# A change to a kernel

A Trainium2 kernel in Tile. Each change is traced through the code before it is run; then its result is given, and at the end why.

## The inputs

From the reference program:

~~~python
D_MODEL = 2048
BATCH = 1
SEQ = 512
DEPTH = 1
MEM_LEN = 256
EPS = 1e-6
NEG = -1e30
BIG = 1e30
NSA_HEADS = 8
NSA_KV_HEADS = 2
NSA_GROUP = NSA_HEADS // NSA_KV_HEADS
NSA_DK = 128
NSA_DV = 128
CMP_LEN = 32
CMP_STRIDE = 16
CMP_HIDDEN = 256
SEL_BLOCK = 64
SEL_TOP = 16
WINDOW = 512
NSA_QBLOCK = 64
GLA_HEADS = 4
GLA_DK = 128
GLA_DV = 256
GLA_GATE_RANK = 16
GLA_GATE_NORM = 16.0
GLA_CHUNK = 64
D_MIX = NSA_HEADS * NSA_DV + GLA_HEADS * GLA_DV
MEM_HEADS = 4
MEM_DH = 128
D_FF = -(-8 * D_MODEL // (3 * 256)) * 256
IN_SIZES = (
    NSA_HEADS * NSA_DK,
    NSA_KV_HEADS * NSA_DK, NSA_KV_HEADS * NSA_DV,
    NSA_KV_HEADS * NSA_DK, NSA_KV_HEADS * NSA_DV,
    NSA_KV_HEADS * NSA_DK, NSA_KV_HEADS * NSA_DV,
    3 * NSA_HEADS,
    GLA_HEADS * GLA_DK, GLA_HEADS * GLA_DK,
    GLA_HEADS * GLA_DV,
    GLA_GATE_RANK,
    GLA_HEADS * GLA_DV,
)
D_IN = sum(IN_SIZES)
kernel_name = 'hymba_nsa_gla_alibi_memory_block'
~~~

The reference program's inputs, by name, type and shape:

~~~text
x: float32 [1, 512, 2048]
mem: float32 [1, 256, 2048]
g_mix: float32 [1, 2048]
w_in: float32 [1, 2048, 5672]
b_nsa_gate: float32 [1, 24]
g_q: float32 [1, 128]
g_kc: float32 [1, 128]
g_ks: float32 [1, 128]
g_kw: float32 [1, 128]
pe_k: float32 [1, 32, 128]
pe_v: float32 [1, 32, 128]
w_ck1: float32 [1, 4096, 256]
w_ck2: float32 [1, 256, 128]
w_cv1: float32 [1, 4096, 256]
w_cv2: float32 [1, 256, 128]
g_nsa_out: float32 [1, 128]
w_gk2: float32 [1, 16, 512]
b_gk: float32 [1, 512]
g_gla_out: float32 [1, 256]
w_out: float32 [1, 2048, 2048]
g_cross: float32 [1, 2048]
g_mem: float32 [1, 2048]
w_cq: float32 [1, 2048, 512]
w_ck: float32 [1, 2048, 512]
w_cv: float32 [1, 2048, 512]
g_cq: float32 [1, 128]
g_ck: float32 [1, 128]
w_co: float32 [1, 512, 2048]
g_ffn: float32 [1, 2048]
w_gu: float32 [1, 2048, 11264]
w_down: float32 [1, 5632, 2048]
~~~

## The kernel

This version passes the check below. Lines that stand in the diff are not repeated here, as marked.

~~~python
import math
from contextlib import ExitStack
import numpy as np
import concourse.bass as bass
import concourse.tile as tile
from concourse import mybir
from concourse._compat import with_exitstack
F32 = mybir.dt.float32
F32R = mybir.dt.float32r
U32 = mybir.dt.uint32
AF = mybir.ActivationFunctionType
OP = mybir.AluOpType
AX = mybir.AxisListType
T = 512
D = 2048
KT = D // 128
MEM = 256
NT = T // 128
D_FF = 5632
NF = D_FF // 128
FCH = 11
FT = NF // FCH
# ... lines 23 to 31 stand in the diff
for _name, _w in (("g_mix", 16), ("g_cross", 16), ("g_mem", 16), ("g_ffn", 16), ("g_q", 1), ("g_kc", 1),
                  ("g_ks", 1), ("g_kw", 1), ("g_nsa", 1), ("g_gla", 2), ("b_gk", 4), ("g_cq", 1), ("g_ck", 1),
                  ("b_gate", 1), ("pe_k", 32), ("pe_v", 32), ("eps", 1), ("one", 1), ("valid", 4)):
    SV[_name] = (_n, _n + _w)
    _n += _w
NSV = _n
@with_exitstack
def hybrid_block(ctx: ExitStack, tc: tile.TileContext, x_t, mem_t, sv, cmat, mreset, umask, w_a, w_gate, w_b,
                 w_gk2, w_c1, w_c2, w_out, w_cq, w_ck, w_cv, w_co, w_gu, w_down, y_t):
# ... lines 41 to 52 stand in the diff
    def split(hi, lo, src, gain=None):
        if gain is None:
            S.copy(hi, src)
            V.tensor_sub(lo, src, hi)
        else:
            S.activation(hi, src, AF.Copy, scale=gain)
            V.scalar_tensor_tensor(lo, src, gain, hi, op0=OP.mult, op1=OP.subtract)
    def split_row(src, gain=None, tag="X"):
        pair = row(tag, F32R), row(tag, F32R)
        split(*pair, src, gain)
# ... lines 63 to 76 stand in the diff
            c = a % 1024
            return hi[:, c:c + n], lo[:, c:c + n]
    def mm3(ps, lhs, rhs, start, stop):
        mm(ps, lhs[0], rhs[0], start=start, stop=False)
        mm(ps, lhs[0], rhs[1], start=False, stop=False)
# ... lines 82 to 148 stand in the diff
    acc = [bank("mm") for _ in range(NT)]
    for kt in range(KT):
        if kt % 4 == 0:
            w = Weights(w_b[0, kt // 4], 2048)
        xr = row("U")
        nc.sync.dma_start(xr, x_t[:, kt, :])
        xt = split_row(xr, vec("g_mix", kt))
        xg.append(xt)
        if kt == 0:
            S.activation(ss, xr, AF.Square)
        else:
            sq = row("sq")
            S.activation(sq, xr, AF.Square)
            V.tensor_add(ss, ss, sq)
        for i in range(NT):
            mm3(acc[i], part(xt, 128 * i, 128), w(512 * (kt % 4), 512), start=kt == 0, stop=kt == KT - 1)
    rs = token_norm(ss, D)
    rc = token_norm_col(ss, D, NT)
# ... lines 167 to 184 stand in the diff
        return project(Weights(w_a[n], 2048), xg)
    ga = row("U")
    gates = pool.tile([128, NT, 24], F32, name="gates")
    ps = project(Weights(w_gate, 56 * KT), xg, m=56)
    V.tensor_mul(ga[:56], ps, rs[:56])
    sg = row("q1")
    V.tensor_scalar(sg[32:56], ga[32:56], vec("b_gate", p=slice(32, 56)), None, op0=OP.add)
    S.activation(sg[32:56], sg[32:56], AF.Exp, scale=-1.0)
    V.tensor_scalar(sg[32:56], sg[32:56], 1.0, None, op0=OP.add)
    V.reciprocal(sg[32:56], sg[32:56])
    pg = bank()
    for i in range(NT):
        PE.transpose(pg[:, 24 * i:24 * i + 24], sg[32:56, 128 * i:128 * i + 128], ident[32:56, 32:56])
    V.tensor_copy(gates, pg[:, :24 * NT].rearrange("p (i h) -> p i h", h=24))
    gcmp = gates.rearrange("p i (h b) -> p i h b", b=3)[:, :, :, 0]
    va = SV["valid"][0]
# ... lines 201 to 207 stand in the diff
        V.tensor_mul(k, ps, rs)
        return q, k
    def gla_head(h, q, k):
        c, u = row("U"), row("U")
        pz = bank()
        mm(pz, gk2[:, 128 * h:128 * h + 128], ga[:16], start=True, stop=True)
        b = vec("b_gk", h)
        t1 = row("sq")
        S.activation(t1, pz, AF.Abs, bias=b)
        S.activation(t1, t1, AF.Exp, scale=-1.0)
        S.activation(t1, t1, AF.Ln, bias=one)
        la = row("q1")
        V.tensor_scalar(la, pz, b, 0.0, op0=OP.add, op1=OP.min)
        V.tensor_sub(la, la, t1)
        V.tensor_tensor_scan(c, reset, la, 0.0, op0=OP.mult, op1=OP.add)
        e64 = sb([128, 8], "e64", 2)
        e128 = sb([128, 4], "e128", 2)
        c8 = c.rearrange("p (n s) -> p n s", s=64)
        V.tensor_copy(e64, c8[:, :, 63])
        V.tensor_sub(u.rearrange("p (n s) -> p n s", s=64), e64[:, :, None].to_broadcast([128, 8, 64]), c8)
        at = sb([128, 1280], "P", 2)
        G.memset(at[:, :512], 0.0)
        diag = at[:, :512].rearrange("p (j i) -> p j i", i=128)
        def place(n, ps):
            m = um[n // 4][:, 128 * (n % 4):128 * (n % 4) + 128][:, None, :].to_broadcast([128, NT, 128])
            V.copy_predicated(diag, m, ps.rearrange("p (j i) -> p j i", i=128))
        ps = bank()
        for j in range(NT):
            b = slice(128 * j, 128 * j + 128)
            mm(ps[:, b], k[:, b], q[:, b], start=True, stop=True)
        place(7, ps)
        def level(s, ex):
            def v(t):
                return t.rearrange("p (n t s) -> p n t s", t=2, s=s)
            V.tensor_mul(v(ex)[:, :, 0], v(k)[:, :, 0], v(ex)[:, :, 0])
            V.tensor_mul(v(ex)[:, :, 1], v(q)[:, :, 1], v(ex)[:, :, 1])
            return ex
        for n, s in enumerate(LEVELS):
            ex = row("e")
            e4 = ex.rearrange("p (n t s) -> p n t s", t=2, s=s)
            if s == 64:
                src = [u.rearrange("p (n t s) -> p n t s", t=2, s=s), c.rearrange("p (n t s) -> p n t s", t=2, s=s)]
                sign = 1.0
            else:
                c3 = c.rearrange("p (n s) -> p n s", s=2 * s)
                V.tensor_sub(ex.rearrange("p (n s) -> p n s", s=2 * s), c3,
                             c3[:, :, s - 1:s].to_broadcast([128, T // (2 * s), 2 * s]))
                src = [e4, e4]
                sign = -1.0
            S.activation(e4[:, :, 0], src[0][:, :, 0], AF.Exp, scale=sign / GATE_NORM)
            S.activation(e4[:, :, 1], src[1][:, :, 1], AF.Exp, scale=1.0 / GATE_NORM)
            qk = level(s, ex)
            ps = bank()
            for j in range(NT):
                b = slice(128 * j, 128 * j + 128)
                mm(ps[:, b], qk[:, b], qk[:, b], start=True, stop=True)
            place(n, ps)
        for s, e in ((128, e64), (256, e128)):
            half = s // 2
            ev = e.rearrange("p (n t) -> p n t", t=2)
            cv_ = c.rearrange("p (n t s) -> p n t s", t=2, s=half)[:, :, 1]
            uv_ = u.rearrange("p (n t s) -> p n t s", t=2, s=half)[:, :, 0]
            shp = [128, T // s, half]
            V.tensor_add(cv_, cv_, ev[:, :, 0:1].to_broadcast(shp))
            V.tensor_add(uv_, uv_, ev[:, :, 1:2].to_broadcast(shp))
            if s == 128:
                V.tensor_add(e128, ev[:, :, 0], ev[:, :, 1])
            ex = row("e")
            e4 = ex.rearrange("p (n t s) -> p n t s", t=2, s=s)
            S.activation(e4[:, :, 0], u.rearrange("p (n t s) -> p n t s", t=2, s=s)[:, :, 0], AF.Exp,
                         scale=1.0 / GATE_NORM)
            S.activation(e4[:, :, 1], c.rearrange("p (n t s) -> p n t s", t=2, s=s)[:, :, 1], AF.Exp,
                         scale=1.0 / GATE_NORM)
            qk = level(s, ex)
            ps = bank()
            if s == 128:
                mm(ps[:, 0:128], qk[:, 0:128], qk[:, 128:256], start=True, stop=True)
                mm(ps[:, 128:256], qk[:, 256:384], qk[:, 384:512], start=True, stop=True)
                V.tensor_copy(at[:, 512:640], ps[:, 0:128])
                V.tensor_copy(at[:, 1152:1280], ps[:, 128:256])
            else:
                mm(ps[:, 0:256], qk[:, 0:128], qk[:, 256:512], start=True, stop=True)
                mm(ps[:, 256:512], qk[:, 128:256], qk[:, 256:512], start=True, stop=True)
                V.tensor_copy(at[:, 640:1152], ps)
        return at
    def gla_out(h, at):
        off = (512, 896, 1152)
        os = []
        pn = None
        for m in range(2):
            o = bank()
            col = 256 * (h % 2) + 128 * m
            for j in range(NT):
                v = vl[h // 2][j][:, col:col + 128]
                mm(o[:, 128 * j:128 * j + 128], v, at[:, 128 * j:128 * j + 128], start=j == 0, stop=j in (0, 3))
                if j < 3:
# ... lines 304 to 331 stand in the diff
            p8 = vecs[:, a:a + 8][:, :, None].to_broadcast([128, 8, 31])
            for kv in range(2):
                src = us[kv].rearrange("p (n l) -> p l n", l=16)
# ... lines 335 to 345 stand in the diff
        V.tensor_mul(h1, pre, h1)
        pt = bank()
        for m in range(2):
            PE.transpose(pt[:, 64 * m:64 * m + 64], h1[:, 128 * m:128 * m + 128], ident[:64, :64])
        ht = sb([128, 2, 64], "ht", 1)
        V.tensor_copy(ht, pt[:, :128].rearrange("p (m n) -> p m n", n=64))
        return ht
    def short_rows(n):
        us = []
        for kv in range(2):
            ps = in_tile(n + kv)
            u = row("U")
# ... lines 358 to 395 stand in the diff
        sm = sb([128, 3, NT], "sm", 2)
# ... lines 397 to 404 stand in the diff
        V.tensor_sub(pc, mn[:, 0, :][:, :, None].to_broadcast([128, NT, 32]), pc)
        S.activation(pc, pc, AF.Exp)
        V.reduce_sum(sm[:, 0, :], pc, axis=AX.X)
        ps_ = []
        for b in range(2):
            p = sb([128, 1280], "P", 2)
# ... lines 411 to 417 stand in the diff
                S.activation(pi, pi, AF.Exp, bias=mn[:, 1 + b, i:i + 1], scale=-1.0,
                             accum_out=sm[:, 1 + b, i:i + 1])
            ps_.append(p)
        cf = sb([128, 3, NT], "cf", 2)
        V.reciprocal(cf, sm)
        V.tensor_mul(cf, cf, gates[:, :, 3 * h:3 * h + 3].rearrange("p i b -> p b i"))
        V.tensor_mul(pc, pc, cf[:, 0, :][:, :, None].to_broadcast([128, NT, 32]))
# ... lines 425 to 460 stand in the diff
        nsa_head(h)
    for m in range(8):
        ps = in_tile(24 + m)
        r1, e = row("q1"), row("e")
        V.tensor_mul(r1, ps, rs)
        S.activation(e, r1, AF.Exp, scale=-1.0)
# ... lines 467 to 488 stand in the diff
            S.activation(ss, xr, AF.Square)
        else:
            sq = row("sq")
            S.activation(sq, xr, AF.Square)
            V.tensor_add(ss, ss, sq)
    mixp = [split_row(t) for t in mix]
    xs = []
    for m in range(KT):
# ... lines 497 to 504 stand in the diff
        ps = project(Weights(w_out[m], 2048), mixp)
# ... lines 506 to 527 stand in the diff
        mn = sb([128, 3, NT], "mn", 2)
        halves = []
        for a in range(2):
            s = bank()
            for i in range(2):
                mm(s[:, MEM * i:MEM * i + MEM], cq[h][:, 128 * (2 * a + i):128 * (2 * a + i) + 128], ck[h],
                   start=True, stop=True)
            p = row("e")
            V.tensor_reduce(mn[:, 0, 2 * a:2 * a + 2], s.rearrange("p (i n) -> p i n", i=2), axis=AX.X, op=OP.max,
                            negate=True)
            for i in range(2):
                j = 2 * a + i
                S.activation(p[:, MEM * i:MEM * i + MEM], s[:, MEM * i:MEM * i + MEM], AF.Exp,
                             bias=mn[:, 0, j:j + 1], scale=1.0, accum_out=sm[:, 0, j:j + 1])
            V.reciprocal(mn[:, 1, 2 * a:2 * a + 2], sm[:, 0, 2 * a:2 * a + 2])
            for i in range(2):
                j = 2 * a + i
                pi = p[:, MEM * i:MEM * i + MEM]
                V.tensor_scalar(pi, pi, mn[:, 1, j:j + 1], None, op0=OP.mult)
            halves.append(p)
        o = bank()
        for b in range(2):
            tp = bank()
            for i in range(NT):
                c = MEM * (i % 2) + 128 * b
                PE.transpose(tp[:, 128 * i:128 * i + 128], halves[i // 2][:, c:c + 128], ident)
# ... lines 554 to 560 stand in the diff
        w = Weights(w_co[mq], 2048)
        for mi in range(4):
            m = 4 * mq + mi
            ps = bank("mm")
            for h in range(4):
                mm3(ps, w(512 * h + 128 * mi, 128), oc[h], start=h == 0, stop=h == 3)
            residual(m, ps, xs[m], ss)
            x2g.append(split_row(xs[m], vec("g_ffn", m)))
    rs = token_norm(ss, D)
    def gate_up(f):
        pg = project(Weights(w_gu[2 * f], 2048), x2g)
        pu = project(Weights(w_gu[2 * f + 1], 2048), x2g)
        g1, s1 = row("q1"), row("sq")
        V.tensor_mul(g1, pg, rs)
# ... lines 575 to 581 stand in the diff
            for mi in range(4):
                m = 4 * mq + mi
                ps = bank("mm")
                for f in range(FT):
                    mm3(ps, w(512 * mi + 128 * f, 128), hs[f], start=f == 0, stop=f == FT - 1)
                V.tensor_add(xs[m], ps, xs[m])
                if c == FCH - 1:
                    nc.sync.dma_start(y_t[m], xs[m])
    hs = []
    for f in range(NF):
        hs.append(gate_up(f))
        if f % FT == 0 and f:
            down(f // FT - 1, hs[f - FT:f])
    down(FCH - 1, hs[-FT:])
_OUT = (16, 128, 512)
def _a_tiles(w):
    k, n = w.shape
    return np.ascontiguousarray(w.reshape(k // 128, 128, n // 128, 128).transpose(2, 1, 0, 3)).reshape(
        n // 128, 128, k)
def _b_group(w):
    return np.ascontiguousarray(w.reshape(4, 4, 128, w.shape[1]).transpose(0, 2, 1, 3)).reshape(4, 128, -1)
# ... lines 603 to 619 stand in the diff
        um[:, a] = (j // (2 * s) == i // (2 * s)) & (j % (2 * s) < s) & (i % (2 * s) >= s)
    um[:, 7] = j == i
    return cm, reset, um.reshape(128, 1024)
def _pack(inputs):
    a = {k: np.asarray(v) for k, v in inputs.items()}
    f = np.float32
    w_in = a["w_in"][0]
    cols = {}
    o = 0
    for name, n in (("q", 1024), ("k_c", 256), ("v_c", 256), ("k_s", 256), ("v_s", 256), ("k_w", 256), ("v_w", 256),
                    ("g", 24), ("q_l", 512), ("k_l", 512), ("v_l", 1024), ("a_l", 16), ("r_l", 1024)):
        cols[name] = w_in[:, o:o + n]
        o += n
    tiles = []
    for h in range(GH):
        tiles += [cols["q_l"][:, 128 * h:128 * h + 128], cols["k_l"][:, 128 * h:128 * h + 128]]
    for name in ("k_c", "v_c", "k_s", "k_w", "q", "r_l"):
        tiles.append(cols[name])
    w_a = _a_tiles(np.concatenate(tiles, axis=1))
    wg = np.zeros((D, 56), f)
    wg[:, 0:16] = cols["a_l"]
    wg[:, 32:56] = cols["g"]
    w_gate = np.ascontiguousarray(wg.reshape(KT, 128, 56).transpose(1, 0, 2)).reshape(128, KT * 56)
    w_b = np.stack([_b_group(cols["v_l"][:, :512]), _b_group(cols["v_l"][:, 512:]),
                    _b_group(np.concatenate([cols["v_s"], cols["v_w"]], axis=1))])
    def col(v):
        return v.reshape(-1, 128).T
    sv = np.zeros((128, NSV), f)
    def put(name, v):
        s = SV[name]
        sv[:, s[0]:s[1]] = v
    for name in ("g_mix", "g_cross", "g_mem", "g_ffn", "g_q", "g_kc", "g_ks", "g_kw", "b_gk", "g_cq", "g_ck"):
        put(name, col(a[name][0]))
    put("g_nsa", col(a["g_nsa_out"][0]))
    put("g_gla", col(a["g_gla_out"][0]))
    sv[32:56, SV["b_gate"][0]] = a["b_nsa_gate"][0]
    put("pe_k", a["pe_k"][0].T)
    put("pe_v", a["pe_v"][0].T)
    put("eps", 1e-6)
    put("one", 1.0)
    put("valid", (np.arange(128)[:, None] + 128 * np.arange(4)[None, :] >= 31).astype(f))
    def c1(w):
        return np.ascontiguousarray(w.reshape(4, 8, 128, 256).transpose(0, 2, 1, 3)).reshape(4, 128, 2048)
    def c2(w):
        return w.reshape(2, 128, 128).transpose(1, 0, 2)
    gu = a["w_gu"][0]
    wgu = np.ascontiguousarray(gu.reshape(KT, 128, 2, NF, 128).transpose(3, 2, 1, 0, 4)).reshape(2 * NF, 128, 2048)
    dn = a["w_down"][0]
    wdn = np.ascontiguousarray(dn.reshape(FCH, FT, 128, 4, 4, 128).transpose(0, 3, 2, 4, 1, 5)).reshape(
        FCH, 4, 128, 2048)
    co = np.ascontiguousarray(a["w_co"][0].reshape(4, 128, 4, 512).transpose(2, 1, 0, 3)).reshape(4, 128, 2048)
    cm, reset, um = _constants()
    return {
        "x_t": np.ascontiguousarray(a["x"][0].T.reshape(KT, 128, T).transpose(1, 0, 2)),
        "mem_t": np.ascontiguousarray(a["mem"][0].T.reshape(KT, 128, MEM).transpose(1, 0, 2)).reshape(128, KT * MEM),
        "sv": sv, "cmat": cm, "mreset": reset, "umask": um, "w_a": w_a, "w_gate": w_gate, "w_b": w_b,
        "w_gk2": np.ascontiguousarray(a["w_gk2"][0]),
        "w_c1": np.stack([c1(a["w_ck1"][0]), c1(a["w_cv1"][0])]),
        "w_c2": np.ascontiguousarray(np.stack([c2(a["w_ck2"][0]), c2(a["w_cv2"][0])], axis=1)),
        "w_out": _a_tiles(a["w_out"][0]), "w_cq": _a_tiles(a["w_cq"][0]), "w_ck": _a_tiles(a["w_ck"][0]),
        "w_cv": _b_group(a["w_cv"][0]), "w_co": co, "w_gu": wgu, "w_down": wdn,
    }
def kernel(**inputs):
    import concourse.bacc as bacc
    from concourse.bass_utils import run_bass_kernel_spmd
    arrays = _pack(inputs)
    nc = bacc.Bacc("TRN2", target_bir_lowering=False, num_devices=1)
    args = [nc.dram_tensor(k, v.shape, mybir.dt.from_np(v.dtype), kind="ExternalInput").ap()
            for k, v in arrays.items()]
    args.append(nc.dram_tensor("out_0_dram", _OUT, F32, kind="ExternalOutput").ap())
    with tile.TileContext(nc) as tc:
        hybrid_block(tc, *args)
    r = run_bass_kernel_spmd(nc, [arrays], core_ids=[0])
    y = r.results[0]["out_0_dram"].reshape(D, T)
    return np.ascontiguousarray(y.T).reshape(1, T, D)
~~~

## The check

Each version is built for the chip and then run in the instruction-level simulator with its race detector on. The run must end, and the outputs must be finite and agree with the reference within bounds. A version can fail by a data race, a semaphore race, a deadlock, NaN or inf, wrong values, a read of memory that it has not written, or a refusal by the build. The simulator fills memory that was never written with NaN and refuses most reads of bytes that still belong to an earlier tile. Tile gives a tile its slot at its first write; tiles of one tag take their slots in the order in which the code first writes them, while other ready work may be reordered; a deadlock over slots is found when the kernel is built.

## Change 1, to the kernel above

~~~diff
--- before.py
+++ after.py
@@ -23,9 +23,11 @@
 NH = 8
 GH = 4
 GATE_NORM = 16.0
+EPS = 1e-6
 HEAD_SCALE = 128.0 ** -0.5
 LEVELS = (64, 32, 16, 8, 4, 2, 1)
 POFF = (0, 128, 384, 768)
+PTB = 1
 TOFF = (0, 512, 896, 1152)
 SV = {}
 _n = 0
@@ -41,12 +43,13 @@
     nc = tc.nc
     V, S, G, PE = nc.vector, nc.scalar, nc.gpsimd, nc.tensor
     pool = ctx.enter_context(tc.tile_pool(name="sb", bufs=1))
+    dram = ctx.enter_context(tc.tile_pool(name="dram", bufs=12, space=bass.MemoryType.DRAM))
     psp = ctx.enter_context(tc.tile_pool(name="ps", bufs=1, space=bass.MemoryType.PSUM))
     def sb(shape, tag, bufs, dt=F32):
         return pool.tile(shape, dt, name=tag, tag=tag, bufs=bufs)
     def bank(tag="at"):
         return psp.tile([128, 512], F32, name=tag, tag=tag, bufs=4)
-    BUFS = {"X": 32, "U": 26, "e": 2, "q1": 2, "sq": 2, "rs": 2, "nb": 1, "ss": 1}
+    BUFS = {"X": 32, "U": 21, "Q": 4, "e": 2, "q1": 2, "sq": 3, "sh": 1, "sl": 1, "rs": 2, "nb": 1, "ss": 1}
     def row(tag, dt=F32):
         return sb([128, 512], tag, BUFS[tag], dt)
     mm = PE.matmul
@@ -63,14 +66,14 @@
         return pair
     class Weights:
         def __init__(self, src, cols):
-            raw = sb([128, 2048], "w", 2)
-            nc.sync.dma_start(raw[:, :cols], src)
             self.parts = []
             with tc.high_priority(offset=400):
                 for a in range(0, cols, 1024):
                     b = min(a + 1024, cols)
+                    raw = sb([128, 1024], "w", 3)
+                    nc.sync.dma_start(raw[:, :b - a], src[:, a:b])
                     hi, lo = sb([128, 1024], "wh", 3, F32R), sb([128, 1024], "wl", 3, F32R)
-                    split(hi[:, :b - a], lo[:, :b - a], raw[:, a:b])
+                    split(hi[:, :b - a], lo[:, :b - a], raw[:, :b - a])
                     self.parts.append((hi, lo))
         def __call__(self, a, n):
             hi, lo = self.parts[a // 1024]
@@ -82,67 +85,122 @@
         mm(ps, lhs[1], rhs[0], start=False, stop=stop)
     def part(pair, a, n):
         return pair[0][:, a:a + n], pair[1][:, a:a + n]
-    def weights(src, cols):
-        w = sb([128, 2048], "w", 2)[:, :cols]
-        nc.sync.dma_start(w, src)
-        return w
     vecs = pool.tile([128, NSV], F32, name="vecs")
-    cm = pool.tile([128, 896], F32, name="cm")
+    cm = pool.tile([128, 768], F32, name="cm")
     um = [row("U").bitcast(U32) for _ in range(2)]
     gk2 = row("U")[:16]
     reset = row("U")
-    c2 = pool.tile([128, 2, 2, 128], F32, name="c2")
     S.dma_start(vecs, sv)
     S.dma_start(cm, cmat)
     for i in range(2):
         S.dma_start(um[i], umask[:, 512 * i:512 * i + 512])
     S.dma_start(reset, mreset)
     S.dma_start(gk2, w_gk2)
-    S.dma_start(c2, w_c2)
     S.preload_act_table_set("natural_log_exp_and_others")
-    ident, ones = cm[:, 0:128], cm[:, 128:256]
-    dist, cdist = cm[:, 256:768], cm[:, 768:896]
+    ident = cm[:, 0:128]
+    ones_r = pool.tile([128, 128], F32R, name="ones_r")
+    dist, cdist = cm[:, 128:640], cm[:, 640:768]
     def vec(name, i=0, p=slice(0, 128)):
         a = SV[name][0] + i
         return vecs[p, a:a + 1]
     eps, one = vec("eps"), vec("one")
+    S.activation(ones_r, ident, AF.Copy, bias=1.0, scale=0.0)
     gains = pool.tile([128, 2], F32, name="gains")
     V.tensor_scalar(gains[:, 0:1], vec("g_q"), -HEAD_SCALE, None, op0=OP.mult)
     V.tensor_scalar(gains[:, 1:2], vec("g_cq"), HEAD_SCALE, None, op0=OP.mult)
     g_q, g_cq = gains[:, 0:1], gains[:, 1:2]
-    def inv_rms(dst, src, n, p=slice(0, 128)):
-        S.activation(dst, src, AF.Ln, bias=eps[p], scale=1.0 / n)
+    def inv_rms(dst, src, n, tmp):
+        S.activation(dst, src, AF.Ln, bias=eps, scale=1.0 / n)
         S.activation(dst, dst, AF.Exp, scale=-0.5)
+        S.activation(tmp, dst, AF.Square)
+        V.scalar_tensor_tensor(tmp, src, n * EPS, tmp, op0=OP.add, op1=OP.mult)
+        V.tensor_scalar(tmp, tmp, -0.5 / n, 1.5, op0=OP.mult, op1=OP.add)
+        V.tensor_mul(dst, dst, tmp)
+    def column_sums(sq, cols=T):
+        hi, lo = row("sh", F32R)[:, :cols], row("sl", F32R)[:, :cols]
+        split(hi, lo, sq)
+        ps = bank()[:, :cols]
+        mm(ps, ones_r, hi, start=True, stop=False)
+        mm(ps, ones_r, lo, start=False, stop=True)
+        return ps
     def token_norm(ss, n, cols=T):
-        ps = bank()
-        mm(ps[:, :cols], ones, ss, start=True, stop=True)
         rs = row("rs")[:, :cols]
-        inv_rms(rs, ps[:, :cols], n)
+        inv_rms(rs, column_sums(ss, cols), n, row("sq")[:, :cols])
         return rs
     def token_norm_col(ss, n, tiles):
         ps = bank()
         for i in range(tiles):
-            mm(ps[:, i:i + 1], ss[:, 128 * i:128 * i + 128], ones[:, 0:1], start=True, stop=True)
+            mm(ps[:, i:i + 1], ss[:, 128 * i:128 * i + 128], one, start=True, stop=True)
         rc = sb([128, 4], "rc", 2)[:, :tiles]
-        inv_rms(rc, ps[:, :tiles], n)
+        inv_rms(rc, ps[:, :tiles], n, sb([128, 4], "rt", 1)[:, :tiles])
         return rc
     def head_norm(ps, rs, gain, dst, cols=T):
         q1 = row("q1")[:, :cols]
         V.tensor_mul(q1, ps, rs)
         sq = row("sq")[:, :cols]
         S.activation(sq, q1, AF.Square)
-        pn = bank()[:, :cols]
-        mm(pn, ones, sq, start=True, stop=True)
-        r = row("sq")[:, :cols]
-        inv_rms(r, pn, 128)
-        V.scalar_tensor_tensor(dst, q1, gain, r, op0=OP.mult, op1=OP.mult)
+        pn = column_sums(sq, cols)
+        r, t = row("sq")[:, :cols], row("sq")[:, :cols]
+        inv_rms(r, pn, 128, t)
+        if isinstance(dst, tuple):
+            V.scalar_tensor_tensor(t, q1, gain, r, op0=OP.mult, op1=OP.mult)
+            split(*dst, t)
+        else:
+            V.scalar_tensor_tensor(dst, q1, gain, r, op0=OP.mult, op1=OP.mult)
     def project(w, src, cols=T, m=128):
         ps = bank("mm")
         for kt in range(len(src)):
-            f = mm3 if isinstance(w, Weights) else mm
-            lhs = w(m * kt, m) if isinstance(w, Weights) else w[:, m * kt:m * kt + m]
-            f(ps[:m, :cols], lhs, src[kt], start=kt == 0, stop=kt == len(src) - 1)
+            mm3(ps[:m, :cols], w(m * kt, m), src[kt], start=kt == 0, stop=kt == len(src) - 1)
         return ps[:m, :cols]
+    def natural(src, lhs, cols, dsts, scale):
+        acc = [bank("mm") for _ in dsts]
+        for kq in range(4):
+            w = Weights(src[kq], 4 * cols)
+            for k in range(4):
+                kt = 4 * kq + k
+                for i in range(len(dsts)):
+                    mm3(acc[i][:, :cols], lhs(kt, i), w(cols * k, cols), start=kt == 0, stop=kt == KT - 1)
+        for i, d in enumerate(dsts):
+            r = scale() if i == 0 else r
+            if isinstance(d, tuple):
+                split(*d, acc[i][:, :cols], r[:, i:i + 1])
+            else:
+                S.activation(d, acc[i][:, :cols], AF.Copy, scale=r[:, i:i + 1])
+    mg = []
+    ssm = row("ss")
+    for kq in range(4):
+        t = sb([128, 1024], "w", 3)
+        nc.sync.dma_start(t, mem_t[:, 1024 * kq:1024 * kq + 1024])
+        for k2 in range(2):
+            pair = row("X", F32R), row("X", F32R)
+            for k in range(2):
+                kt = 4 * kq + 2 * k2 + k
+                p = part(pair, MEM * k, MEM)
+                split(*p, t[:, MEM * (2 * k2 + k):MEM * (2 * k2 + k) + MEM], vec("g_mem", kt))
+                mg.append(p)
+            a = t[:, 512 * k2:512 * k2 + 512]
+            if kq + k2 == 0:
+                S.activation(ssm, a, AF.Square)
+            else:
+                sq = row("sq")
+                S.activation(sq, a, AF.Square)
+                V.tensor_add(ssm, ssm, sq)
+    sm_ = ssm[:, :MEM]
+    def mem_scale():
+        V.tensor_add(sm_, sm_, ssm[:, MEM:])
+        return token_norm_col(sm_, D, 2)
+    cv = [row("U") for _ in range(2)]
+    natural(w_cv, lambda kt, i: part(mg[kt], 128 * i, 128), 512, cv, mem_scale)
+    rsm = token_norm(sm_, D, MEM)
+    ck = [row("U") for _ in range(2)]
+    for h in range(4):
+        ps = project(Weights(w_ck[h], 2048), mg, MEM)
+        head_norm(ps, rsm, vec("g_ck"), ck[h // 2][:, MEM * (h % 2):MEM * (h % 2) + MEM], MEM)
+    memkv = []
+    for t in ck + cv:
+        d = dram.tile([128, 512], F32, name="memkv")
+        nc.sync.dma_start(d, t)
+        memkv.append(d)
     xg = []
     ss = row("ss")
     vl = []
@@ -167,18 +225,6 @@
     vl.append([row("U") for _ in range(NT)])
     for i in range(NT):
         V.tensor_scalar(vl[0][i], acc[i], rc[:, i:i + 1], None, op0=OP.mult)
-    def natural(src, lhs, cols, dsts, scale, load=Weights):
-        acc = [bank("mm") for _ in dsts]
-        for kq in range(4):
-            w = load(src[kq], 4 * cols)
-            for k in range(4):
-                kt = 4 * kq + k
-                for i in range(len(dsts)):
-                    f = mm3 if load is Weights else mm
-                    rhs = w(cols * k, cols) if load is Weights else w[:, cols * k:cols * k + cols]
-                    f(acc[i][:, :cols], lhs(kt, i), rhs, start=kt == 0, stop=kt == KT - 1)
-        for i, d in enumerate(dsts):
-            S.activation(d, acc[i][:, :cols], AF.Copy, scale=scale[:, i:i + 1])
     def x_lhs(kt, i):
         return part(xg[kt], 128 * i, 128)
     def in_tile(n):
@@ -201,7 +247,7 @@
     V.tensor_mul(gcmp, gcmp, vecs[:, va:va + NT][:, :, None].to_broadcast([128, NT, NH]))
     mix = [None] * KT
     def gla_prepare(h):
-        q, k = row("U"), row("U")
+        q, k = row("Q"), row("Q")
         ps = in_tile(2 * h)
         V.scalar_tensor_tensor(q, ps, HEAD_SCALE, rs, op0=OP.mult, op1=OP.mult)
         ps = in_tile(2 * h + 1)
@@ -304,28 +350,30 @@
                     n = 128 * (3 - j)
                     mm(o[:, 128 * j + 128:512], v, at[:, off[j]:off[j] + n], start=j == 0, stop=False)
             os.append(o)
-        pn = bank()
-        for m in range(2):
-            sq = row("sq")
-            S.activation(sq, os[m], AF.Square)
-            mm(pn, ones, sq, start=m == 0, stop=m == 1)
+        sq, s1 = row("sq"), row("sq")
+        S.activation(sq, os[0], AF.Square)
+        S.activation(s1, os[1], AF.Square)
+        V.tensor_add(sq, sq, s1)
+        pn = column_sums(sq)
         r = row("sq")
-        inv_rms(r, pn, 256)
+        inv_rms(r, pn, 256, row("sq"))
         for m in range(2):
             t = row("U")
             V.scalar_tensor_tensor(t, os[m], vec("g_gla", m), r, op0=OP.mult, op1=OP.mult)
-            mix[8 + 2 * h + m] = t
+            d = dram.tile([128, 512], F32, name="gla")
+            nc.sync.dma_start(d, t)
+            mix[8 + 2 * h + m] = d
     for h in range(GH):
         q, k = gla_prepare(h)
-        if h == 1:
+        if h == 2:
             vl.append([row("U") for _ in range(NT)])
-            natural(w_b[1], x_lhs, 512, vl[1], rc)
+            natural(w_b[1], x_lhs, 512, vl[1], lambda: rc)
         at = gla_head(h, q, k)
         gla_out(h, at)
     def compress(which, us, pe):
         acc = bank()
         for lu in range(4):
-            w = weights(w_c1[which, lu], 2048)
+            w = Weights(w_c1[which, lu], 2048)
             blk = row("U").rearrange("p (l n) -> p l n", n=64)
             G.memset(blk, 0.0)
             a = SV[pe][0] + 8 * lu
@@ -335,11 +383,12 @@
                 l0 = 8 * (lu % 2)
                 n0 = lu // 2
                 V.tensor_add(blk[:, :, 32 * kv:32 * kv + 31], src[:, l0:l0 + 8, n0:n0 + 31], p8)
+            pair = split_row(blk.rearrange("p l n -> p (l n)"), tag="U")
             for l in range(8):
-                mm(acc[:64, :256], blk[:, l, :], w[:, 256 * l:256 * l + 256],
-                   start=lu == 0 and l == 0, stop=lu == 3 and l == 7)
+                mm3(acc[:64, :256], part(pair, 64 * l, 64), w(256 * l, 256),
+                    start=lu == 0 and l == 0, stop=lu == 3 and l == 7)
         pre = acc[:64, :256]
-        h1 = sb([64, 256], "h1", 1)
+        h1 = row("nb")[:64, :256]
         S.activation(h1, pre, AF.Exp, scale=-1.0)
         V.tensor_scalar(h1, h1, 1.0, None, op0=OP.add)
         V.reciprocal(h1, h1)
@@ -358,38 +407,40 @@
             V.tensor_mul(u, ps, rs)
             us.append(u)
         return us
-    kc = pool.tile([128, 64], F32, name="kc")
+    c2 = row("U").rearrange("p (a m d) -> p a m d", a=2, m=2)
+    nc.sync.dma_start(c2, w_c2)
+    kc = pool.tile([128, 64], F32R, name="kch"), pool.tile([128, 64], F32R, name="kcl")
     ht = compress(0, short_rows(8), "pe_k")
     pk = bank()
     for m in range(2):
         mm(pk[:, :64], c2[:, 0, m, :], ht[:, m, :], start=m == 0, stop=m == 1)
     sk = sb([128, 64], "sk", 1)
     S.activation(sk, pk[:, :64], AF.Square)
-    pn = bank()
-    mm(pn[:, :64], ones, sk, start=True, stop=True)
+    pn = column_sums(sk, 64)
     rk = sb([128, 64], "rk", 1)
-    inv_rms(rk, pn[:, :64], 128)
-    V.scalar_tensor_tensor(kc, pk[:, :64], vec("g_kc"), rk, op0=OP.mult, op1=OP.mult)
-    vc = pool.tile([32, 2, 128], F32, name="vc")
+    inv_rms(rk, pn[:, :64], 128, sk)
+    V.scalar_tensor_tensor(sk, pk[:, :64], vec("g_kc"), rk, op0=OP.mult, op1=OP.mult)
+    split(*kc, sk)
+    vc = pool.tile([32, 256], F32R, name="vch"), pool.tile([32, 256], F32R, name="vcl")
     ht = compress(1, short_rows(10), "pe_v")
     pv = bank()
     for kv in range(2):
         for m in range(2):
             mm(pv[:32, 128 * kv:128 * kv + 128], ht[:, m, 32 * kv:32 * kv + 32], c2[:, 1, m, :],
                start=m == 0, stop=m == 1)
-    V.tensor_copy(vc, pv[:32, :256].rearrange("p (a b) -> p a b", b=128))
+    split(*vc, pv[:32, :256])
     keys = [[None, None], [None, None]]
     for b in range(2):
         for kv in range(2):
             ps = in_tile(12 + 2 * b + kv)
-            keys[b][kv] = row("U")
+            keys[b][kv] = row("U", F32R), row("U", F32R)
             head_norm(ps, rs, vec(("g_ks", "g_kw")[b]), keys[b][kv])
-    vsw = [row("U") for _ in range(NT)]
-    natural(w_b[2], x_lhs, 512, vsw, rc)
+    vsw = [(row("U", F32R), row("U", F32R)) for _ in range(NT)]
+    natural(w_b[2], x_lhs, 512, vsw, lambda: rc)
     def nsa_head(h):
         kv = h // 4
         slope = 2.0 ** -(h + 1)
-        qn = row("U")
+        qn = row("Q", F32R), row("Q", F32R)
         head_norm(in_tile(16 + h), rs, g_q, qn)
         nb = row("nb")
         V.tensor_scalar(nb, dist, slope, None, op0=OP.mult)
@@ -397,8 +448,7 @@
         mn = sb([128, 3, NT], "mn", 2)
         psc = bank()
         for i in range(NT):
-            mm(psc[:, 32 * i:32 * i + 32], qn[:, 128 * i:128 * i + 128], kc[:, 32 * kv:32 * kv + 32],
-               start=True, stop=True)
+            mm3(psc[:, 32 * i:32 * i + 32], part(qn, 128 * i, 128), part(kc, 32 * kv, 32), start=True, stop=True)
         pc = sb([128, NT, 32], "pc", 2)
         V.scalar_tensor_tensor(pc.rearrange("p i n -> p (i n)"), cdist, slope, psc[:, :128], op0=OP.mult, op1=OP.add)
         V.tensor_reduce(mn[:, 0, :], pc, axis=AX.X, op=OP.min)
@@ -411,7 +461,7 @@
             for i in range(NT):
                 n = 128 * (i + 1)
                 s = bank()
-                mm(s[:, :n], qn[:, 128 * i:128 * i + 128], keys[b][kv][:, :n], start=True, stop=True)
+                mm3(s[:, :n], part(qn, 128 * i, 128), part(keys[b][kv], 0, n), start=True, stop=True)
                 pi = p[:, POFF[i]:POFF[i] + n]
                 V.tensor_tensor_reduce(pi, s[:, :n], nb[:, 512 - n:], scale=1.0, scalar=3e38, op0=OP.add,
                                        op1=OP.min, accum_out=mn[:, 1 + b, i:i + 1])
@@ -425,36 +475,35 @@
         pct = bank()
         for i in range(NT):
             PE.transpose(pct[:32, 128 * i:128 * i + 128], pc[:, i, :], ident)
-        pcs = row("U")[:32]
-        S.copy(pcs, pct[:32])
+        pcs = row("e", F32R)[:32], row("e", F32R)[:32]
+        split(*pcs, pct[:32])
         pts = []
         for b in range(2):
             for i in range(NT):
                 n = 128 * (i + 1)
                 pi = ps_[b][:, POFF[i]:POFF[i] + n]
                 V.tensor_scalar(pi, pi, cf[:, 1 + b, i:i + 1], None, op0=OP.mult)
-            pt = sb([128, 1280], "PT", 2)
+            pt = sb([128, 1280], "PH", PTB, F32R), sb([128, 1280], "PL", PTB, F32R)
             for j in range(NT):
                 n = 128 * (NT - j)
                 tp = bank()
                 for i in range(j, NT):
                     PE.transpose(tp[:, 128 * (i - j):128 * (i - j) + 128],
                                  ps_[b][:, POFF[i] + 128 * j:POFF[i] + 128 * j + 128], ident)
-                (S.copy if j % 2 else V.tensor_copy)(pt[:, TOFF[j]:TOFF[j] + n], tp[:, :n])
+                split(*part(pt, TOFF[j], n), tp[:, :n])
             pts.append(pt)
         o = bank()
-        mm(o, vc[:, kv, :], pcs, start=True, stop=False)
+        mm3(o, part(vc, 128 * kv, 128), pcs, start=True, stop=False)
         for b in range(2):
             for j in range(NT):
                 col = 256 * b + 128 * kv
-                mm(o[:, 128 * j:], vsw[j][:, col:col + 128], pts[b][:, TOFF[j]:TOFF[j] + 128 * (NT - j)],
-                   start=False, stop=b == 1 and j == NT - 1)
+                mm3(o[:, 128 * j:], part(vsw[j], col, 128), part(pts[b], TOFF[j], 128 * (NT - j)),
+                    start=False, stop=b == 1 and j == NT - 1)
         sq = row("sq")
         S.activation(sq, o, AF.Square)
-        pn = bank()
-        mm(pn, ones, sq, start=True, stop=True)
+        pn = column_sums(sq)
         r = row("sq")
-        inv_rms(r, pn, 128)
+        inv_rms(r, pn, 128, row("sq"))
         mix[h] = row("U")
         V.scalar_tensor_tensor(mix[h], o, vec("g_nsa"), r, op0=OP.mult, op1=OP.mult)
     for h in range(NH):
@@ -467,22 +516,10 @@
         V.tensor_scalar(e, e, 1.0, None, op0=OP.add)
         V.reciprocal(e, e)
         V.tensor_mul(r1, r1, e)
-        V.tensor_mul(mix[8 + m], mix[8 + m], r1)
-    mg = []
-    ssm = row("ss")[:, :MEM]
-    for kq in range(4):
-        t = sb([128, 1280], ("P", "PT")[kq % 2], 2)[:, :1024]
-        nc.sync.dma_start(t, mem_t[:, 1024 * kq:1024 * kq + 1024])
-        for k in range(4):
-            mt = t[:, 256 * k:256 * k + 256]
-            if kq + k == 0:
-                S.activation(ssm, mt, AF.Square)
-            else:
-                sq = row("sq")[:, :MEM]
-                S.activation(sq, mt, AF.Square)
-                V.tensor_add(ssm, ssm, sq)
-            V.tensor_scalar(mt, mt, vec("g_mem", 4 * kq + k), None, op0=OP.mult)
-            mg.append(mt)
+        t = row("U")
+        nc.sync.dma_start(t, mix[8 + m])
+        V.tensor_mul(t, t, r1)
+        mix[8 + m] = t
     def residual(m, ps, xr, ss):
         V.tensor_add(xr, ps, xr)
         if m == 0:
@@ -497,8 +534,6 @@
         t = row("U")
         nc.sync.dma_start(t, x_t[:, m, :])
         xs.append(t)
-    rsm = token_norm(ssm, D, MEM)
-    rcm = token_norm_col(ssm, D, 2)
     ss = row("ss")
     x1g = []
     for m in range(KT):
@@ -506,22 +541,16 @@
         residual(m, ps, xs[m], ss)
         x1g.append(split_row(xs[m], vec("g_cross", m)))
     rs = token_norm(ss, D)
+    ckt, cv = [row("U") for _ in range(2)], [row("U") for _ in range(2)]
+    for t, d in zip(ckt + cv, memkv):
+        nc.sync.dma_start(t, d)
+    ck = [ckt[h // 2][:, MEM * (h % 2):MEM * (h % 2) + MEM] for h in range(4)]
     cq = []
     for h in range(4):
         ps = project(Weights(w_cq[h], 2048), x1g)
-        t = row("U")
+        t = row("Q")
         head_norm(ps, rs, g_cq, t)
         cq.append(t)
-    ck = []
-    for h in range(4):
-        if h % 2 == 0:
-            t2 = row("U")
-        ps = project(weights(w_ck[h], 2048), mg, MEM)
-        t = t2[:, MEM * (h % 2):MEM * (h % 2) + MEM]
-        head_norm(ps, rsm, vec("g_ck"), t, MEM)
-        ck.append(t)
-    cv = [row("U") for _ in range(2)]
-    natural(w_cv, lambda kt, i: mg[kt][:, 128 * i:128 * i + 128], 512, cv, rcm, weights)
     oc = []
     for h in range(4):
         sm = sb([128, 3, NT], "sm", 2)
@@ -554,7 +583,7 @@
             pt = row("U")
             (S.copy if b else V.tensor_copy)(pt, tp)
             mm(o, cv[b][:, 128 * h:128 * h + 128], pt, start=b == 0, stop=b == 1)
-        oc.append(split_row(o, tag="U"))
+        oc.append(split_row(o))
     ss = row("ss")
     x2g = []
     for mq in range(4):
@@ -575,7 +604,13 @@
         S.activation(s1, g1, AF.Silu)
         V.tensor_mul(s1, s1, rs)
         V.tensor_mul(g1, pu, s1)
-        return split_row(g1, tag="U")
+        c, i = divmod(f, FT)
+        if i == 0 and c % 2 == 0:
+            return split_row(g1, tag="U")
+        t = sb([128, 1280], ("P", "P", "PH", "PL")[i], 2 if i < 2 else PTB, F32R)
+        pair = t[:, :512], t[:, 512:1024]
+        split(*pair, g1)
+        return pair
     def down(c, hs):
         for mq in range(4):
             w = Weights(w_down[c, mq], 2048)
@@ -603,17 +638,16 @@
 def _constants():
     f = np.float32
     p = np.arange(128)
-    cm = np.zeros((128, 896), f)
+    cm = np.zeros((128, 768), f)
     cm[:, 0:128] = np.eye(128, dtype=f)
-    cm[:, 128:256] = 1.0
     d = p[:, None] + 384 - np.arange(512)[None, :]
-    cm[:, 256:768] = np.where(d >= 0, d, 1e33)
+    cm[:, 128:640] = np.where(d >= 0, d, 1e33)
     reset = np.zeros((128, 512), f)
     reset[:] = np.arange(512) % 64 != 0
     t = p[:, None, None] + 128 * np.arange(4)[None, :, None]
     n = np.arange(32)[None, None, :]
     cd = np.where((t >= 16 * n + 31) & (n < 31), t - (16 * n + 15.5), 1e33)
-    cm[:, 768:896] = cd.reshape(128, 128)
+    cm[:, 640:768] = cd.reshape(128, 128)
     j, i = p[:, None], p[None, :]
     um = np.zeros((128, 8, 128), np.uint32)
     for a, s in enumerate(LEVELS):
~~~

### Trace

1. Hunks in order.
   - Constants: `EPS`, `PTB = 1`.
   - Pools: a DRAM pool; `BUFS` with U 26→21, new Q 4, sq 3, sh 1, sl 1.
   - `Weights`: tag w becomes 3 × [128,1024], one DMA per half.
   - Setup: `weights` removed, cm shrinks to 768 columns, `ones_r` is F32R, c2 moves to a U row.
   - Norms: `inv_rms` gains a Newton step, `column_sums` is added, `head_norm` may write a pair.
   - `natural` and the memory K/V work move to the front, with results stored in DRAM as `memkv`.
   - GLA: q/k take tag Q, `vl[1]` is built at h == 2, outputs go to DRAM tiles "gla".
   - `compress` uses mm3 with split pairs; h1 lives in nb.
   - NSA: kc, vc, keys, vsw, qn, pcs and the transposed probabilities become hi/lo pairs; tag PT ×2 becomes PH and PL, each with `PTB` slots.
   - Cross attention reloads memkv, cq takes Q, oc takes X.
   - FFN: hidden pairs live in U, P, PH and PL.
   - `_constants`: cm offsets.

2. Does SBUF still hold it?
   - Rows: 32+21+4+2+2+3+1+1+2+1+1 = 70, × 2048 = 143360.
   - w 12288, wh and wl 24576, P 10240, PH and PL 10240. Subtotal 200704.
   - Small tiles: vecs 148×4 = 592, cm 3072, ones_r 512, gains 8, gates 384, e64 and e128 96, kc pair 512, vc pair 2048, ht 512, sk and rk 512, rc and rt 48, mn/sm/cf 288, pc 1024. Sum 9608.
   - Total 210312, plus roughly 220 if small tiles are rounded to 32 bytes. The Trainium skill's SBUF page gives about 208 KiB usable, 212992 bytes. The old layout came to about 212088 by the same count, so this one is smaller and space holds.

3. Constants. `_constants` puts eye at 0:128, dist at 128:640 and cdist at 640:768; the kernel reads `cm[:, 128:640]` and `cm[:, 640:768]`. They agree. `ones_r` is `Copy(0*ident + 1)`, a finite 1.0, written after the DMA of cm. `one` is `vec("one")`, a [128,1] column of ones, legal as the fp32 moving operand in `token_norm_col`.

4. Newton step. dst = (v/n+eps)^-1/2, with src holding v. tmp = dst² · (v + n·EPS), about n; then tmp·(-0.5/n)+1.5 is about 1. The scaling is right. In the kc path sk is tmp: its last reader is the split in `column_sums(sk, 64)`, which precedes the Square that overwrites it, and sk is then rewritten from pk. Values close.

5. Memory prologue. mg takes 4·2·2 = 16 X slots of 32. The w tile t holds 1024 columns, four 256-wide k-tiles; `MEM * (2 * k2 + k)` reaches 768..1024 at the end. `sm_` adds `ssm[:, MEM:]` once, inside `mem_scale`, called at i == 0 only, before `token_norm(sm_, ...)`. ss has one slot; the later `ss` waits for the last read of ssm, and nothing before that read needs the new tile. memkv is stored from ck+cv and reloaded in the same order. That closes.

6. sq, three slots. `head_norm` holds sq, r and t: exactly three. In `gla_out` sq and s1 are followed by r and a fourth tile; s1 dies at the add, sq at the split, both ahead of `inv_rms`. No cycle.

7. U slots in NSA. keys 8 + vsw 8 = 16; mix[0..3] make 20 of 21. From head 4 the kv = 0 keys (4 tiles) are free: 12 + 8 = 20. Later xs 16 + ckt/cv 4 + pt 1 = 21. It fits, tightly, with each pt freed by its two matmuls.

8. Do PH and PL suffice with `PTB = 1`? Lines: `for b in range(2):` … `pt = sb([128, 1280], "PH", PTB, F32R), sb([128, 1280], "PL", PTB, F32R)` … `split(*part(pt, TOFF[j], n), tp[:, :n])` … `pts.append(pt)`. Only after the loop come `o = bank()`, `mm3(o, part(vc, ...), pcs, start=True, ...)` and the reads `part(pts[b], ...)`.
   - b=0: PH#0 and PL#0 take the only slots at the split for j=0. Their last readers are the mm3 calls with pts[0] into o.
   - b=1: PH#1's first write is `S.copy(hi, src)` at j=0. It needs PH#0 released, hence every pts[0] matmul finished.

9. Could the scheduler run the pts[0] matmuls early, since they do not read pts[1]? They write o, so o must get a bank first. `bank()` uses tag "at" with `bufs=4`. First writes in this tag follow code order: tp(1,0), tp(1,1), tp(1,2), tp(1,3), then o.
   - tp(0,0..3) are read by the splits into PH#0/PL#0 and release normally.
   - tp(1,0..3) then take all four "at" banks; their transposes read ps_[1] and can run.
   - Each tp(1,j) is released only after its split into PH#1/PL#1.
   - o is the fifth tile and needs one of those four banks back.
   
   Cycle: o waits for tp(1,0) to be released; that waits for the split into PH#1; that waits for PH#0's release; that waits for the matmuls of pts[0] into o. Reordering cannot break it, since none of these is ready work. The former "PT" with 2 slots let both b tiles live together. The cycle exists at head 0 on every schedule.

10. Remaining places.
   - pcs holds both e slots, freed by the first mm3 into o; nothing between wants e.
   - FFN: c even uses U, P, PH, PL; c odd uses P, P, PH, PL. f=4 takes the second P slot before down(0); f=8 takes U before down(1). PH and PL are taken after the previous down in code order. It closes.
   - x2g wants 32 X while oc holds 8; the waiting splits come after 12 pairs, and oc is released by matmuls that do not read x2g.
   - DRAM tiles: 4 memkv and 8 gla.

11. Weighing: space, values and the prologue hold on the printed lines. The one fault is the slot cycle between PH/PL (one slot each) and the four "at" banks in `nsa_head`, certain and found while the kernel is built. The forecast is a deadlock.

Verdict before the run: it deadlocks (chance of passing: 3 in 100).

### Result

The version deadlocked.

~~~text
DeadlockException: Deadlock detected!
Tile nb_4514 (needed by I-4515, InstTensorScalarPtr from kernel.py::446) is waiting for a slot of tag 'nb' (without tag= or offset=, a tile's tag is its name) of pool 'sb' (bufs=1); all of that tag's slots are held by nb_4240.
Tile PH_4084 (needed by I-4091, InstTensorCopy from kernel.py::58) is waiting for a slot of tag 'PH' (without tag= or offset=, a tile's tag is its name) of pool 'sb' (bufs=1); all of that tag's slots are held by PH_4056.
Tile at_4108 (needed by I-4109, InstMatmult from kernel.py::83) is waiting for a slot of tag 'at' (without tag= or offset=, a tile's tag is its name) of pool 'ps' (bufs=4); all of that tag's slots are held by at_4086, at_4093, at_4099, at_4104.
Tile q1_4766 (needed by I-4767, InstTensorTensor from kernel.py::139) is waiting for a slot of tag 'q1' (without tag= or offset=, a tile's tag is its name) of pool 'sb' (bufs=2); all of that tag's slots are held by q1_4218, q1_4492.
Tile mm_5813 (needed by I-5814, InstMatmult from kernel.py::83) is waiting for a slot of tag 'mm' (without tag= or offset=, a tile's tag is its name) of pool 'ps' (bufs=4); all of that tag's slots are held by mm_4717, mm_4991, mm_5265, mm_5539.
Tile wh_6081 (needed by I-6083, InstTensorCopy from kernel.py::58) is waiting for a slot of tag 'wh' (without tag= or offset=, a tile's tag is its name) of pool 'sb' (bufs=3); all of that tag's slots are held by wh_5803, wh_5809, wh_6075.
Tile w_6215 (needed by I-6216, InstDMACopy from kernel.py::74) is waiting for a slot of tag 'w' (without tag= or offset=, a tile's tag is its name) of pool 'sb' (bufs=3); all of that tag's slots are held by w_6079, w_6144, w_6150.
If the tiles on a line above must be live at the same time, raise bufs= for their tag or give some of them another tag.
  line 724, in kernel: with tile.TileContext(nc) as tc:
~~~

## Trying a fix

Steps 8 and 9 found this fault: PH_4084 waits for PH_4056, and at_4108, which is `o`, waits for at_4086, at_4093, at_4099 and at_4104. The repair must let the first half's products finish before the second half needs PH and PL. A second slot would overrun step 2's space.

~~~diff
--- before.py
+++ after.py
@@ -478,5 +478,6 @@
         pcs = row("e", F32R)[:32], row("e", F32R)[:32]
         split(*pcs, pct[:32])
-        pts = []
+        o = bank()
+        mm3(o, part(vc, 128 * kv, 128), pcs, start=True, stop=False)
         for b in range(2):
             for i in range(NT):
@@ -492,11 +493,7 @@
                                  ps_[b][:, POFF[i] + 128 * j:POFF[i] + 128 * j + 128], ident)
                 split(*part(pt, TOFF[j], n), tp[:, :n])
-            pts.append(pt)
-        o = bank()
-        mm3(o, part(vc, 128 * kv, 128), pcs, start=True, stop=False)
-        for b in range(2):
             for j in range(NT):
                 col = 256 * b + 128 * kv
-                mm3(o[:, 128 * j:], part(vsw[j], col, 128), part(pts[b], TOFF[j], 128 * (NT - j)),
+                mm3(o[:, 128 * j:], part(vsw[j], col, 128), part(pt, TOFF[j], 128 * (NT - j)),
                     start=False, stop=b == 1 and j == NT - 1)
         sq = row("sq")
~~~

`o` now takes its bank before any transpose of the two halves, and each half's products directly follow its splits, so PH and PL are released without a further bank. Three banks remain for the transposes, each freed by its split. The accumulation order and flags are unchanged, and no byte is added. The remaining risk is a later fault that this one hid: U is full at 21 in cross attention. Chance of passing: 84 in 100.

The patched version passed the check.

The pass confirms that taking `o` before the `b` loop and consuming each half inside it removes the cycle; the patched version was not run on a chip. The patch cures the fault for the check and keeps `PTB = 1`. It gives up one "at" bank, which `o` now holds through both halves. Moving each `mm3` into the transposing `j` loop looks possible too. No run tested the early bank for `o` and the products inside the `b` loop apart.

## Why change 1 failed

The rule that decides is in the section on the check: a tile takes its slot at its first write, in code order within a tag. A slot returns only after its tile's last access, here its last reader.

Before the change, tag "PT" had two slots, so the copies of b=1 could finish and free their banks while the first half still waited for `o`.

On a chip. The build stops while the instructions are being ordered, so no program exists and nothing reaches a chip.

The trace in hindsight. The forecast was right. Step 9 decided it, resting on step 8, and both hold. One remark in step 7 is false: in cross attention each `pt` is read by one matmul, `mm(o, cv[b][:, 128 * h:128 * h + 128], pt, start=b == 0, stop=b == 1)`, not by two. The two matmuls of a head read two different `pt` tiles, and the count of 21 does not depend on this. The recount gives 70 rows, 200704 bytes before the small tiles, 9608 bytes of small tiles and 210312 in total. The earlier layout gives 212088.

The stopped build confirmed the cycle. It did not settle the Newton step, the U and X counts or the FFN slots. The patched version keeps those lines and passed, which supports the closings in steps 2 to 7 and 10, apart from the remark above.

To carry over. When a change cuts a tag to one slot, check whether the last reader of the first tile writes a tile of another tag whose slots are all taken earlier by tiles that wait for the second one. Here an accumulator shared its tag with the transposes first written before it.
